# A change to a kernel

A Trainium2 kernel in raw Bass. Each change is traced through the code before it is run; then its result is given, and at the end why.

## The inputs

From the reference program:

~~~python
D_MODEL = 2048
BATCH = 1
SEQ = 1024
DEPTH = 1
DEC_BATCH = 1
DEC_SEQ = 64
PAST_LEN = 1024
CHUNK = 64
WINDOW = 128
WIN_CHUNKS = WINDOW // CHUNK
HEAD_DIM = 64
N_Q_HEADS = 16
N_KV_HEADS = 4
GQA_GROUP = N_Q_HEADS // N_KV_HEADS
ATTN_WIDTH = N_Q_HEADS * HEAD_DIM
KV_WIDTH = N_KV_HEADS * HEAD_DIM
GLA_HEADS = 4
GLA_DK = 512
GLA_DV = 1024
GLA_HK = GLA_DK // GLA_HEADS
GLA_HV = GLA_DV // GLA_HEADS
GLA_RANK = 16
GLA_TAU = 16.0
NORM_EPS = 1e-6
IN_SIZES = (ATTN_WIDTH, KV_WIDTH, KV_WIDTH, ATTN_WIDTH,
            GLA_DK, GLA_DK, GLA_DV, GLA_DV, GLA_RANK, D_MODEL, D_MODEL)
IN_COLS = sum(IN_SIZES)
kernel_name = 'hybrid_swa_sink_gla_stream_step'
_drawn_inputs = setup_inputs
def setup_inputs(seed: int = 0) -> dict:
    key = jax.random.key(seed)
    ks = jax.random.split(key, 18)
    f32 = jnp.float32
    L = min(WINDOW, PAST_LEN)
    nrm = lambda k, shape: jax.random.normal(k, shape, f32)
    return {
        'x_prompt': nrm(ks[0], (BATCH, SEQ, D_MODEL)),
        'x_sample': nrm(ks[1], (DEC_BATCH, DEC_SEQ, D_MODEL)),
        'cache_k': nrm(ks[2], (DEPTH, DEC_BATCH, L, N_KV_HEADS, HEAD_DIM)),
        'cache_v': nrm(ks[3], (DEPTH, DEC_BATCH, L, N_KV_HEADS, HEAD_DIM)),
        'state_gla': nrm(ks[4], (DEPTH, DEC_BATCH, GLA_HEADS, GLA_HK, GLA_HV)),
        'norm_pre': 1.0 + 0.05 * nrm(ks[5], (DEPTH, D_MODEL)),
        'norm_post': 1.0 + 0.05 * nrm(ks[6], (DEPTH, D_MODEL)),
        'w_in': nrm(ks[7], (DEPTH, D_MODEL, IN_COLS)) * D_MODEL ** -0.5,
        'b_gate': 0.01 * nrm(ks[8], (DEPTH, 2 * D_MODEL)),
        'attn_sinks': 0.5 * nrm(ks[9], (DEPTH, N_Q_HEADS)),
        'w_forget_up': nrm(ks[10], (DEPTH, GLA_RANK, GLA_DK)) * GLA_RANK ** -0.5,
        'b_forget': 0.1 * nrm(ks[11], (DEPTH, GLA_DK)),
        'gla_norm': 1.0 + 0.05 * nrm(ks[12], (DEPTH, GLA_HV)),
        'w_branch_attn': nrm(ks[13], (DEPTH, ATTN_WIDTH, D_MODEL)) * ATTN_WIDTH ** -0.5,
        'w_branch_gla': nrm(ks[14], (DEPTH, GLA_DV, D_MODEL)) * GLA_DV ** -0.5,
        'w_out': nrm(ks[15], (DEPTH, D_MODEL, D_MODEL)) * D_MODEL ** -0.5,
    }
def setup_inputs(seed=0):
    import zlib
    import numpy as np
    out = dict(_drawn_inputs(seed))
    spreads = {}
    factors = {'b_gate': 8.0, 'attn_sinks': 8.0}
    for name, (base, spread) in spreads.items():
        noise = np.random.default_rng([zlib.crc32(name.encode()), seed]).standard_normal(out[name].shape)
        drawn = base * np.exp(spread * noise) if base else spread * noise
        out[name] = __import__('jax').numpy.asarray(drawn.astype(out[name].dtype))
    for name, factor in factors.items():
        out[name] = (out[name] * factor).astype(out[name].dtype)
    return out
~~~

## The kernel

This version passes the check below. Parts that the changes do not touch are left out, as marked.

~~~python
import concourse.bass as bass
from concourse import mybir
from contextlib import ExitStack
D_MODEL, SEQ, DEC, WINDOW = 2048, 1024, 64, 128
TOKENS = SEQ + DEC
HEADS, KV_HEADS, HEAD_DIM = 16, 4, 64
GROUP = HEADS // KV_HEADS
GLA_HEADS, GLA_DK, GLA_DV, RANK = 4, 128, 256, 16
TAU, EPS = 16.0, 1e-6
CHUNK = 64
P = 128
KT = D_MODEL // P
# ... lines 13 to 19 left out
N_P = 44
MIX_W = 2 * GAW
# ... lines 22 to 43 left out
N_IT = SEQ // P + 1
BLOCKS = 8
LEVELS = BLOCKS - 2
N_T = 15
STEPS = 26
MASKED = -1e30
# ... lines 50 to 56 stand in the diff
    if it is None:
        return [([], j) for j in range(halves)]
    joined = JOINED[:max(0, STEPS - halves)]
# ... lines 60 to 66 left out
def build_trunk(nc, xT, w_tiles, w_lr, w_up, norms, bgate, sinks, gnorm, kT_cache, v_cache, state_in,
# ... lines 68 to 72 left out
    AX = mybir.AxisListType
    p_dram = nc.dram_tensor("p_scratch", [N_P, P, TOKENS], f32).ap()
    g_dram = nc.dram_tensor("gate_scratch", [N_GATE, P, TOKENS], f32).ap()
# ... lines 76 to 79 left out
    with ExitStack() as ctx:
        def sb(name, shape, dt=f32, to=None):
            return (to or ctx).enter_context(nc.sbuf_tensor(name, shape, dt))
        def sem(name):
            return ctx.enter_context(nc.semaphore(name))
# ... lines 85 to 94 left out
        gn_sb = sb("gn_sb", [P, 2])
        gn_half = sb("gn_half", [P, 2])
        sink_sb = sb("sink_sb", [P, HEADS])
        nsink_sb = sb("nsink_sb", [P, HEADS])
        ident = sb("ident", [P, P])
        ones = sb("ones", [P, P])
# ... lines 101 to 122 left out
        with ExitStack() as ph:
            sb("uh_kept", [P, KT, GAW], f32r, ph)
# ... lines 125 to 131 stand in the diff
            th = sb("th", [P, 8, P], f32, ph)
            zs = sb("zs", [P, 8, P], f32, ph)
            v_prev = sb("v_prev", [P, KV_HEADS * HEAD_DIM], f32, ph)
            v_cur = sb("v_cur", [P, KV_HEADS * HEAD_DIM], f32, ph)
            s8 = sb("s8", [P, 2, 2, 2 * P], f32, ph)
            pb = sb("pb", [P, 2, 2, 2 * P], f32, ph)
# ... lines 138 to 146 left out
            vg = sb("vg", [P, GLA_HEADS * GLA_DV], f32, ph)
            ex = sb("ex", [P, 2, 2, BLOCKS, CHUNK], f32, ph)
            ebend = sb("ebend", [P, GLA_HEADS, 2], f32, ph)
            qb = sb("qb", [P, GLA_HEADS, 2, CHUNK], f32, ph)
            qe = sb("qe", [P, 2, 2, LEVELS, CHUNK], f32, ph)
            ke = sb("ke", [P, 2, 2, LEVELS, CHUNK], f32, ph)
# ... lines 153 to 172 stand in the diff
                bh[g] = sb(f"bh{g}", [P, KT, GW], f32r, ph)
                bl[g] = sb(f"bl{g}", [P, KT, GW], f32r, ph)
# ... lines 175 to 215 left out
        bank = [ctx.enter_context(nc.psum_tensor(f"bank{i}", [P, 512], f32)) for i in range(8)]
        s_const = sem("consts_loaded")
        s_cset = sem("consts_set")
# ... lines 219 to 283 left out
        s_clr = sem("attention_buffers_cleared")
# ... lines 285 to 293 left out
        s_tev = sem("transposes_evacuated")
        s_sc = sem("scores_done")
        s_a = sem("scores_biased")
# ... lines 297 to 305 left out
        s_oa = sem("attention_output_ready")
        s_oast = sem("attention_output_stored")
        s_e = sem("decay_sums_done")
        s_ex = sem("decay_exps_done")
        s_qk = sem("decayed_qk_ready")
        s_gs = sem("gla_scores_done")
# ... lines 312 to 325 stand in the diff
        s_og = sem("gla_output_ready")
        s_ogst = sem("gla_output_stored")
        s_vsh = sem("values_shifted")
        s_sst = sem("state_stored")
        s_sld = sem("state_loaded")
# ... lines 331 to 346 left out
        def ge(eng, s, value):
            if not isinstance(value, int) or value > 0:
                eng.wait_ge(s, value)
# ... lines 350 to 380 left out
        block = ctx.enter_context(nc.Block())
        @block.sync
        def _(sp):
# ... lines 384 to 427 left out
            def store_mix(n):
                i, a = n % MIX_PAIRS, MIX_GROUPS[n // MIX_PAIRS] * MIX_W
                if i < N_P // 2:
                    sp.wait_ge(s_cm, 3 * n + 3)
                    dst = p_dram[2 * i:2 * i + 2, :, a:a + MIX_W]
                else:
                    sp.wait_ge(s_mth, tanh_pairs(n + 1))
                    dst = g_dram[2 * i - N_P:2 * i - N_P + 2, :, a:a + MIX_W]
# ... lines 436 to 509 left out
            def store_attention(it, nq=P):
                sp.wait_ge(s_oa, 2 * it + 2)
                settle(sp)
                sp.dma_start(o_dram[0:HK, :, tokens(it, nq)].rearrange("t p n -> p t n"), ob[:, :, 0:nq]).then_inc(s_oast, 16)
            def store_gla(it, nq=P):
                sp.wait_ge(s_og, 2 * it + 2)
# ... lines 516 to 523 left out
            sp.wait_ge(s_plo, MIX_Q)
            load_w(PASS_GATE, 1, ROW_LATE)
# ... lines 526 to 532 stand in the diff
            recent = SEQ - WINDOW
            for dst, src in ((k_prompt, p_dram[T_K:T_K + 2, :, recent:SEQ]), (v_prompt, p_dram[T_V:T_V + 2, :, recent:SEQ]),
# ... lines 535 to 537 left out
                sp.dma_start(dst, src).then_inc(s_kv, 16)
# ... lines 539 to 554 left out
            def attend(it, p, m0, count, nxt=True, again=None, fresh=False):
                nq = DEC if isinstance(it, int) and it == N_IT - 1 else P
                if it is None:
                    store_gla(N_IT - 1, DEC)
                    sp.dma_start(state_sample.rearrange("h d v -> d h v"), st[:, 1]).then_inc(s_sst, 16)
                for steps, j in weave(SUBS * count, it):
# ... lines 561 to 579 left out
                    for s in steps:
# ... lines 581 to 583 left out
                        if s == 3 and isinstance(it, int) and it == N_IT - 1:
                            sp.wait_ge(s_su, 8 * it)
                            sp.dma_start(state_prompt.rearrange("h d v -> d h v"), st[:, 0]).then_inc(s_sst, 16)
                            sp.wait_ge(s_sst, 16)
                            sp.dma_start(st[:, 0], state_in.rearrange("h d v -> d h v")).then_inc(s_sld, 16)
# ... lines 589 to 673 left out
            for g in (1, 2):
                def pair(i):
# ... lines 676 to 706 left out
        def _(act):
# ... lines 708 to 763 left out
            for n in range(MIX):
                for q in range(N_Q):
# ... lines 766 to 779 left out
                    if 0 <= t < N_Q:
                        act.wait_ge(s_tld[t % 2], 16 * (t // 2) + 16)
                        act.activation(tok_hi[t], tok_raw[t], ACT.Copy).then_inc(s_thi, 1)
# ... lines 783 to 792 left out
                    if q == 4 and 0 <= b < len(FORGET):
                        act.wait_ge(s_labs, b + 1)
                        act.activation(fexp[0:nq, 0:i1 - i0], fexp[0:nq, 0:i1 - i0], ACT.Exp, scale=-1.0).then_inc(s_lexp, 1)
# ... lines 796 to 802 left out
            def step(s, it, nq, kts, nch):
                lo, hi = kts[0] * P, P + nq
                nk = (P, nq)
                first = isinstance(it, int) and it == 0
                final = isinstance(it, int) and it == N_IT - 1
                if s == 0:
                    ge(act, s_pv, 4 * it)
                    if not first and not final:
                        act.activation(v_prev[:], v_cur[:], ACT.Copy).then_inc(s_vsh, 1)
                        act.wait_ge(s_vsh, it)
                    act.wait_ge(s_pt, N_T * it + 1)
                    act.activation(v_cur[0:nq], bank[2][0:nq, 0:256], ACT.Copy).then_inc(s_tev, 1)
                if 2 <= s < 10:
                    u = s - 2
                    act.wait_ge(s_pt, N_T * it + 2 + u)
# ... lines 818 to 824 left out
                    i.then_inc(s_tev, 1)
                if s < 8:
# ... lines 827 to 829 left out
                    for i in range(2):
                        act.activation(pb[0:nq, u % 2, i, lo:hi], s8[0:nq, u % 2, i, lo:hi], ACT.Exp,
                                       bias=nm[0:nq, u % 2, i:i + 1], scale=HEAD_DIM ** -0.5,
                                       accum_out=rsum[0:nq, u % 2, i:i + 1])
                    act.activation(esink[0:nq, u % 2], snm[0:nq, u % 2], ACT.Exp).then_inc(s_ep, 1)
                if s == 3:
                    act.wait_ge(s_qa, 16 * it + 16)
                    ge(act, s_z2, it)
                    act.activation(th[:, :, 0:nq], qa[:, 10:18, 0:nq], ACT.Tanh, scale=0.5).then_inc(s_tz, 1)
# ... lines 839 to 845 stand in the diff
                if s in (9, 11, 13, 15):
                    hh = (s - 9) // 2
                    ge(act, s_qk, 4 * it + hh - 1)
                    for c in range(nch):
                        act.wait_ge(s_e, 8 * it + nch * hh + c + 1)
                        act.activation(ex[:, hh % 2, c], bank[c][:, :].rearrange("p (b t) -> p b t", t=CHUNK),
                                       ACT.Exp).then_inc(s_ex, 1)
                if s in (10, 12):
                    half = (s - 10) // 2
                    act.wait_ge(s_pt, N_T * it + (10, 12)[half])
                    act.activation(vg[0:nq, half * 512:half * 512 + 512], bank[2][0:nq, :], ACT.Copy).then_inc(s_tev, 1)
# ... lines 857 to 873 stand in the diff
                    act.activation(th[:, :, 0:nq], gl[:, 16:24, 0:nq], ACT.Tanh, scale=0.5).then_inc(s_tg, 1)
            def remake(p, pieces, unit):
                for j in pieces:
# ... lines 877 to 880 left out
                    for q in range(2):
                        i = act.activation(uh0[:, 2 * j + q, :], xa_slot[slot][:, q], ACT.Copy, scale=pre(2 * j + q))
                    i.then_inc(s_uhi, 1)
            def gate_tanh(unit, m):
# ... lines 885 to 887 left out
                act.activation(stage2[:, slot * GAW:(slot + 1) * GAW], stage[:, slot * GAW:(slot + 1) * GAW], ACT.Tanh,
                               bias=bg_half[:, N_EARLY + m:N_EARLY + m + 1], scale=0.5).then_inc(s_th, 1)
# ... lines 890 to 896 left out
            def attend(it, p, m0, count, nxt=True, again=None, fresh=False):
                kts, nch, nq = shape_of(it)
# ... lines 899 to 939 left out
            def tile(g, m, r):
# ... lines 941 to 949 left out
                act.activation(out_sb[g][:, bass.ds(m, 1), 0:GRP[g][1]], bank[r][:, 0:GRP[g][1]].unsqueeze(1),
                               ACT.Copy).then_inc(s_oev2, 1)
            for m in range(KT):
                tile(0, m, m % 2)
            for g in (1, 2):
                def pair(i):
# ... lines 956 to 960 left out
                pair(KT // 2 - 1)
        @block.gpsimd
        def _(pool):
# ... lines 964 to 967 left out
            def roots(n, count):
                pool.wait_ge(s_rst, 2 * n + 2)
# ... lines 970 to 976 stand in the diff
                pool.wait_ge(s_x[3], 16 * (j + 1) + 16)
# ... lines 978 to 981 left out
                pool.tensor_tensor(held_sq, held_x, held_x, ALU.mult).then_inc(s_ssq, 1)
                pool.wait_ge(s_ssq, 3 * j + 2)
                for kh in range(2):
                    pool.tensor_tensor(ssq[:], ssq[:], held_sq[:, kh], ALU.add).then_inc(s_ssq, 1)
                    if kh == 0:
                        pool.wait_ge(s_ssq, 3 * j + 3)
# ... lines 988 to 994 stand in the diff
                gla_roots(it)
            gla_roots(N_IT - 1, DEC)
# ... lines 997 to 999 left out
            for k in range(1, KT, 2):
# ... lines 1001 to 1003 left out
                pool.tensor_tensor(out_sb[2][:, k, 0:w], out_sb[2][:, k, 0:w], x_last[:, k, 0:w], ALU.add).then_inc(s_add[1], 1)
        @block.vector
        def _(dve):
# ... lines 1007 to 1016 left out
            dve.memset(ones[:], 1.0).then_inc(s_cset, 1)
# ... lines 1018 to 1029 left out
            def sum_weights(n, which):
                if n == MIX:
                    return
                if which == 1:
                    dve.wait_ge(s_wr[2], 16 * n + 16)
                    dve.wait_ge(s_wr[3], 16 * n + 16)
                    dve.tensor_tensor(s1_w, a21, a22, ALU.add).then_inc(s_sum, 1)
# ... lines 1037 to 1045 left out
            for j in range(HK):
# ... lines 1047 to 1051 left out
                if j % 2 == 1:
# ... lines 1053 to 1071 left out
                        lo_mix(0, 0)
                    if i == 1:
# ... lines 1074 to 1080 stand in the diff
                    dve.wait_ge(s_pset, 2)
                    dve.wait_ge(s_psq, KT)
# ... lines 1083 to 1085 left out
                dve.tensor_scalar(mean[:, 0:full], ps[:, 0:full], 1.0 / D_MODEL, EPS, ALU.mult, ALU.add).then_inc(s_rst, 1)
                dve.tensor_scalar(mean[0:rest, full:full + 1], ps[0:rest, full:full + 1], 1.0 / D_MODEL, EPS, ALU.mult, ALU.add).then_inc(s_rst, 1)
# ... lines 1088 to 1095 left out
            def spread(n, w, ps, out):
                dve.wait_ge(s_spread, n + 1)
                for b in range(-(-w // 512)):
                    t, size = b * 512, min(512, w - b * 512)
                    dve.tensor_copy(out[:, t:t + size], ps[b][:, 0:size]).then_inc(s_rstd, 1)
# ... lines 1101 to 1107 left out
            for n in range(MIX):
# ... lines 1109 to 1112 left out
                if n > 0:
                    before = MIX_GROUPS[(n - 1) // MIX_PAIRS] * MIX_W + GAW
                    dve.wait_ge(s_mp, N_Q * n)
                    dve.tensor_tensor(c12, u2_buf, c_ps, ALU.add).then_inc(s_post, 1)
                    dve.wait_ge(s_post, taken(n - 1, 6))
                    dve.tensor_tensor(c12, c12, rstd[:, before:before + GAW], ALU.mult).then_inc(s_cm, 1)
# ... lines 1119 to 1124 left out
                if 0 <= b < len(FORGET):
# ... lines 1126 to 1129 left out
                    dve.scalar_tensor_tensor(out=fmin[0:nq, 0:i1 - i0], in0=fexp[0:nq, 0:i1 - i0], scalar=-1.0 / TAU, in1=fmin[0:nq, 0:i1 - i0],
                                             op0=ALU.mult, op1=ALU.add).then_inc(s_la, 1)
# ... lines 1132 to 1138 left out
                dve.tensor_tensor(u2_buf, s1_buf[n % 2], b_ps, ALU.add).then_inc(s_post, 1)
# ... lines 1140 to 1206 left out
                if n == MIX - 1:
                    dve.wait_ge(s_dist, 16)
                    for h in range(HEADS):
                        dve.tensor_scalar(bias[:, h], dist_sb[:], -alibi_slope(h) * HEAD_DIM ** 0.5, None, ALU.mult).then_inc(s_bias, 1)
            dve.wait_ge(s_mp, MIX_Q)
            last = MIX_GROUPS[-1] * MIX_W + GAW
            dve.tensor_tensor(c12, u2_buf, c_ps, ALU.add).then_inc(s_post, 1)
            lo_w(PASS_GATE, 0)
            dve.wait_ge(s_post, taken(MIX - 1, 6))
            dve.tensor_tensor(c12, c12, rstd[:, last:last + GAW], ALU.mult).then_inc(s_cm, 1)
            lo_w(PASS_GATE, 1)
            dve.wait_ge(s_bias, HEADS)
            def step(s, it, nq, kts, nch):
                lo, hi = kts[0] * P, P + nq
                first = isinstance(it, int) and it == 0
                final = isinstance(it, int) and it == N_IT - 1
                def silu_twice(s_tanh, src, done):
                    dve.wait_ge(s_tanh, it + 1)
                    dve.scalar_tensor_tensor(out=zs[:, :, 0:nq], in0=th[:, :, 0:nq], scalar=1.0, in1=src,
                                             op0=ALU.add, op1=ALU.mult).then_inc(done, 1)
                if 1 <= s < 9:
                    u = s - 1
                    dve.wait_ge(s_ep, 8 * it + u + 1)
                    dve.tensor_tensor(den[0:nq, u % 2], rsum[0:nq, u % 2], esink[0:nq, u % 2], ALU.add).then_inc(s_den, 1)
# ... lines 1231 to 1237 left out
                if s < 8:
# ... lines 1239 to 1245 left out
                    for i in range(2):
                        ins = dve.tensor_tensor_reduce(
                            out=s8[0:nq, u % 2, i, lo:hi], in0=bank[u % 2][0:nq, :].rearrange("p (i k) -> p i k", i=2)[:, i, lo:hi],
                            in1=bias[0:nq, h0 + i, lo:hi], scale=1.0, scalar=-3e38, op0=ALU.add, op1=ALU.max,
                            accum_out=m8[0:nq, u % 2, i:i + 1])
                    ins.then_inc(s_a, 1)
                    dve.wait_ge(s_a, 8 * it + u + 1)
                    dve.scalar_tensor_tensor(out=nm[0:nq, u % 2], in0=m8[0:nq, u % 2], scalar=-HEAD_DIM ** -0.5,
                                             in1=nsink_sb[0:nq, h0:h0 + 2], op0=ALU.mult, op1=ALU.min).then_inc(s_nm, 1)
                    dve.wait_ge(s_nm, 8 * it + u + 1)
                    dve.tensor_tensor(snm[0:nq, u % 2], nm[0:nq, u % 2], sink_sb[0:nq, h0:h0 + 2], ALU.add).then_inc(s_snm, 1)
                if s == 5:
                    silu_twice(s_tz, qa[:, 10:18, 0:nq], s_zs)
                if s in (7, 11):
# ... lines 1260 to 1263 left out
                    dve.scalar_tensor_tensor(out=ob[:, 4 * tt:4 * tt + 4, 0:nq],
                                             in0=bank[3][:, :].rearrange("p (j q) -> p j q", j=GROUP)[:, :, 0:nq],
                                             scalar=0.5, in1=zs[:, 4 * tt:4 * tt + 4, 0:nq],
                                             op0=ALU.mult, op1=ALU.mult).then_inc(s_oa, 1)
                if s == 8:
                    dve.wait_ge(s_lch, it + 1)
                    dve.tensor_tensor(lac_lo[0:nq], lac[0:nq], lac_hi[0:nq].bitcast(f32), ALU.subtract).then_inc(s_lcl, 1)
                if s in (10, 12, 14, 16):
# ... lines 1272 to 1278 stand in the diff
                    q, k = (gl[:, t + hh, 0:nq].rearrange("p (c t) -> p c t", t=CHUNK) for t in (0, 4))
                    wide = [P, nch, LEVELS, CHUNK]
                    dve.tensor_copy(ebend[:, hh, 0:nch].unsqueeze(2), e[:, :, 0, CHUNK - 1:CHUNK])
                    dve.tensor_tensor(qb[:, hh, 0:nch], e[:, :, 0], q, ALU.mult)
                    dve.tensor_tensor(kend[:, hh % 2, 0:nch], e[:, :, 7], k, ALU.mult)
                    dve.tensor_tensor(qe[:, hh % 2, 0:nch], e[:, :, 1:7], q.unsqueeze(2).to_broadcast(wide), ALU.mult)
                    dve.tensor_tensor(ke[:, hh % 2, 0:nch], e[:, :, 1:7], k.unsqueeze(2).to_broadcast(wide), ALU.mult).then_inc(s_qk, 1)
                if s in (11, 13, 15, 17):
                    hh = (s - 11) // 2
                    dve.wait_ge(s_gs, 4 * it + hh + 1)
# ... lines 1289 to 1343 stand in the diff
                    dve.wait_ge(s_uhi, NX + X_AGAIN * (p - 1) + j + 1)
                    for q in range(2):
                        k = 2 * j + q
                        i = dve.scalar_tensor_tensor(out=ul0[:, k, :], in0=xa_slot[j % XA_SLOTS][:, q], scalar=pre(k),
                                                     in1=uh0[:, k, :].bitcast(f32), op0=ALU.mult, op1=ALU.subtract)
                    i.then_inc(s_ulo, 1)
            def scale_gate(unit, p, m):
# ... lines 1351 to 1357 left out
                dve.tensor_tensor(stage[:, slot * GAW:(slot + 1) * GAW], bank[6 + slot][:, 0:GAW],
                                  rows[:, p * GAW:(p + 1) * GAW] if isinstance(p, int) else rows[:, bass.ds(p * GAW, GAW)],
                                  ALU.mult).then_inc(s_gz, 1)
# ... lines 1361 to 1367 left out
            def attend(it, p, m0, count, nxt=True, again=None, fresh=False):
                kts, nch, nq = shape_of(it)
# ... lines 1370 to 1400 left out
            def weigh(m, c):
# ... lines 1402 to 1404 left out
                dve.scalar_tensor_tensor(out=ya[:, a:a + w], in0=gate[:, 0, a:a + w], scalar=1.0, in1=bank[c][:, 0:w],
                                         op0=ALU.add, op1=ALU.mult).then_inc(s_ya, 1)
# ... lines 1407 to 1464 left out
            for g in range(3):
                w = GRP[g][1]
                def tile(m, r):
# ... lines 1468 to 1485 left out
                    src = out_sb[g][:, bass.ds(m, 1), 0:w]
# ... lines 1487 to 1514 left out
        def _(pe):
# ... lines 1516 to 1600 left out
            def step(s, it, nq, kts, nch):
                nk = (P, nq)
                first = isinstance(it, int) and it == 0
                final = isinstance(it, int) and it == N_IT - 1
                if s == 0:
# ... lines 1606 to 1610 left out
                    pe.wait_ge(s_kw, 16 * it + (32 if final else 16))
                if 2 <= s < 10:
                    u = s - 2
                    pe.wait_ge(s_pr, 8 * it + u + 1)
                    pe.wait_ge(s_tev, N_T * it + 1 + u)
                    dst = bank[2][:, :].rearrange("p (k i q) -> p k i q", k=2, i=2)
                    for kt in kts:
                        for i in range(2):
                            ins = pe.transpose(dst[0:nk[kt], kt, i, 0:nq], pb[0:nq, u % 2, i, kt * P:kt * P + nk[kt]], ident[0:nq, 0:nq])
                    ins.then_inc(s_pt, 1)
                if s in (0, 2, 4, 6):
                    tile, _ = tiles(s)
# ... lines 1623 to 1629 stand in the diff
                        for half in range(2):
                            r = slice(half * HEAD_DIM, (half + 1) * HEAD_DIM)
                            ins = pe.matmul(bank[half][0:nq, :].rearrange("p (i k) -> p i k", i=2)[:, i, c0:P + nq],
                                            qa[r, tile + i, 0:nq], kw[r, tile // 4, c0:P + nq], start=True, stop=True)
                            if i == 1:
                                ins.then_inc(s_sc, 1)
                if s in (6, 10):
# ... lines 1637 to 1643 stand in the diff
                        pe.wait_ge(s_oa, 2 * it + 1)
                    for kt in kts:
# ... lines 1646 to 1653 left out
                if s in (9, 11, 13, 15):
                    hh = (s - 9) // 2
                    if hh == 0:
                        pe.wait_ge(s_lcl, it + 1)
# ... lines 1658 to 1670 stand in the diff
                    pe.wait_ge(s_tev, N_T * it + (9, 11)[half])
                    for i in range(4):
                        ins = pe.transpose(bank[2][0:nq, i * P:(i + 1) * P], gl[:, 8 + 4 * half + i, 0:nq], ident[:])
                    ins.then_inc(s_pt, 1)
                if s in (11, 13, 15, 17):
# ... lines 1676 to 1681 stand in the diff
                            k, q = (ke[:, hh % 2, c, l], qe[:, hh % 2, c, l]) if l < LEVELS else (gl[:, 4 + hh, r], gl[:, hh, r])
                            ins = pe.matmul(bank[4][r, l * CHUNK:(l + 1) * CHUNK], k, q, start=True, stop=True)
# ... lines 1684 to 1742 stand in the diff
                    start = isinstance(it, int) and (it, j) == (0, 0)
                    if not start:
                        for s in steps:
                            step(s, it, nq, kts, nch)
# ... lines 1747 to 1754 left out
                    products(bank[6 + m % 2], h, uh0, ul0, GAW, s_mg, h == 0, h == 1, range(sub * HK // 2, sub * HK // 2 + HK // 2))
                    if start:
# ... lines 1757 to 1763 stand in the diff
                    pe.wait_ge(s_wlo, 2 * (m + PASS_BRANCH) + h + 1)
                    for g in range(3):
# ... lines 1766 to 1774 left out
            for g in range(3):
                def pair(i):
# ... lines 1777 to 1814 left out
def constants():
    import numpy as np
    ident = np.eye(P, dtype=np.float32)
    q, k = np.arange(P)[:, None], np.arange(2 * P)[None, :]
    seen = (k // CHUNK - q // CHUNK >= 0) & (k // CHUNK - q // CHUNK <= WINDOW // CHUNK)
    dist = np.where(seen, np.abs(q + WINDOW - k), -MASKED).astype(np.float32)
    s, t = np.arange(CHUNK)[:, None], np.arange(CHUNK)[None, :]
    decay = [(s <= t)]
    mask = []
    for w in (32, 16, 8, 4, 2, 1):
        ref = t // (2 * w) * 2 * w + w - 1
        right = t // w % 2 == 1
        decay.append(np.where(right, (s > ref) & (s <= t), (s > t) & (s <= ref)))
        mask.append((s // (2 * w) == t // (2 * w)) & (s // w % 2 == 0) & right)
    decay.append(s > t)
# ... lines 1830 to 1838 stand in the diff
    import concourse.bacc as bacc
    from concourse.bass_utils import run_bass_kernel_spmd
    asc = np.ascontiguousarray
    x = np.concatenate([np.asarray(x_prompt)[0], np.asarray(x_sample)[0]], 0)
    w = np.asarray(w_in)[0]
    cut = np.cumsum([0, 1024, 256, 256, 1024, 512, 512, 1024, 1024, 16, 2048, 2048])
    part = {n: w[:, cut[i]:cut[i + 1]] for i, n in enumerate(("q", "k", "v", "za", "gq", "gk", "gv", "zg", "lr", "ga", "gg"))}
    order = np.arange(HEADS * HEAD_DIM).reshape(2, 2, GROUP, HEAD_DIM).transpose(0, 2, 1, 3).reshape(-1)
# ... lines 1847 to 1853 left out
    ident, dist, decay, mask = constants()
    def per_partition(a):
        return asc(a.reshape(-1, P).T)
    ins = {
        "xT": asc(x.T),
        "w_tiles": w_tiles,
        "w_lr": asc(part["lr"].reshape(KT, P, RANK).transpose(1, 0, 2)),
        "w_up": np.concatenate([up, up, np.asarray(b_forget)[0][None], np.zeros((P - 2 * RANK - 1, up.shape[1]), up.dtype)], 0),
        "norms": asc(np.stack([per_partition(np.asarray(norm_pre)[0]), per_partition(np.asarray(norm_post)[0])], 1)),
# ... lines 1863 to 1887 left out
~~~

## The check

Each version is built for the chip and then run in the instruction-level simulator with its race detector on. The run must end, and the outputs must be finite and agree with the reference within bounds. A version can fail by a data race, a semaphore race, a deadlock, NaN or inf, wrong values, a read of memory that it has not written, or a refusal by the build. The simulator fills memory that was never written with NaN and refuses most reads of bytes that still belong to an earlier tile.

## Change 1, to the kernel above

~~~diff
--- before.py
+++ after.py
@@ -50,7 +50,7 @@
 ALONE = 3
 WITH_LAST = (5, 5, 3)
 JOINED = (19, 21, 25, 23)
-LATE = (18, 19, 20, 21, 25)
+LATE = (25,)
 def alibi_slope(h):
     return 2.0 ** (-8.0 * (h + 1) / HEADS)
 def weave(halves, it):
@@ -125,7 +125,7 @@
             sb("ul_kept", [P, KT, GAW], f32r, ph)
             bias = sb("bias", [P, HEADS, 2 * P], f32, ph)
             mask = sb("mask", [P, 7, CHUNK], f32, ph)
-            decay = sb("decay", [P, 2, BLOCKS * CHUNK], f32r, ph)
+            decay = sb("decay", [P, BLOCKS * CHUNK], f32r, ph)
             lac = sb("lac", [P, 512], f32, ph)
             lac_hi = sb("lac_hi", [P, 512], f32r, ph)
             lac_lo = sb("lac_lo", [P, 512], f32r, ph)
@@ -153,20 +153,19 @@
             kend = sb("kend", [P, 2, 2, CHUNK], f32, ph)
             tm = sb("tm", [P, 7, CHUNK], f32, ph)
             gsc = sb("gsc", [P, GLA_HEADS, 2, CHUNK], f32, ph)
-            kt_tok = sb("kt_tok", [P, 2, GLA_HEADS, GLA_DK], f32, ph)
+            kt_tok = sb("kt_tok", [P, GLA_HEADS, GLA_DK], f32, ph)
             gmean = sb("gmean", [P, GLA_HEADS], f32, ph)
             groot = sb("groot", [P, GLA_HEADS], f32, ph)
-            gdiag = sb("gdiag", [P, GLA_HEADS, P], f32, ph)
             gl = sb("gl", [P, 24, P], f32, ph)
-            sb("early_gap", [P, 596], f32, ph)
+            sb("early_gap", [P, 596 + 1536], f32, ph)
             qa = sb("qa", [P, 18, P], f32, ph)
             kw = sb("kw", [P, 2, 2 * P], f32, ph)
             st = sb("st", [P, 2, GLA_HEADS, GLA_DV], f32, ph)
             dist_sb = sb("dist", [P, 2 * P], f32, ph)
-        os_ = s8[:].rearrange("p u i k -> p (u i k)").rearrange("p (a b q) -> p a b q", a=GLA_HEADS, b=2)
-        sq = pb[:].rearrange("p u i k -> p (u i k)").rearrange("p (a b q) -> p a b q", a=GLA_HEADS, b=2)
+        os_ = s8[:].rearrange("p u i k -> p (u i k)").rearrange("p (a v) -> p a v", a=GLA_HEADS)
+        sq = pb[:].rearrange("p u i k -> p (u i k)").rearrange("p (a v) -> p a v", a=GLA_HEADS)
         ex_flat = ex[:].rearrange("p a b l t -> p (a b l t)")
-        decay_raw = ex_flat[:, 512:1536].rearrange("p (c n) -> p c n", c=2)
+        decay_raw = ex_flat[:, 512:1024]
         with ExitStack() as ph:
             bh, bl = [None] * 3, [None] * 3
             for g in (2, 0, 1):
@@ -312,14 +311,13 @@
         s_gm = sem("gla_scores_masked")
         s_gr = sem("gla_scores_ready")
         s_o = sem("gla_output_products_done")
-        s_oev = sem("gla_output_evacuated")
+        s_oev = sem("gla_outputs_squared")
         s_ds = sem("state_product_done")
         s_su = sem("state_updated")
-        s_rm = sem("gla_square_sums_done")
         s_var = sem("gla_mean_squares_ready")
         s_gpw = sem("gla_roots_ready")
-        s_gdg = sem("gla_root_diagonals_ready")
-        s_rb = sem("gla_roots_spread")
+        s_ot = sem("gla_output_transposed")
+        s_gt = sem("gla_levels_added")
         s_t1 = sem("gla_output_scaled")
         s_z2 = sem("gla_gate_silu")
         s_tg = sem("gla_gate_tanh")
@@ -526,7 +524,7 @@
             load_w(PASS_GATE + 1, 0, ROW_LATE + 1)
             store_mix(MIX - 1)
             sp.wait_ge(s_mp, MIX_Q)
-            for dst, src in ((decay_raw, decay_c.rearrange("p (c n) -> p c n", c=2)), (mask[:], mask_c.rearrange("p (l t) -> p l t", l=7))):
+            for dst, src in ((decay_raw, decay_c), (mask[:], mask_c.rearrange("p (l t) -> p l t", l=7))):
                 sp.dma_start(dst, src).then_inc(s_bc, 16)
             sp.wait_ge(s_st, 16 * MIX)
             load_gla(0)
@@ -839,7 +837,6 @@
                 if s == 7 and first:
                     act.wait_ge(s_bc, 32)
                     act.activation(decay[:], decay_raw, ACT.Copy).then_inc(s_dcy, 1)
-                    act.wait_ge(s_clr, 3)
                 if s == 8:
                     act.wait_ge(s_lac, 16 * it + 16)
                     act.activation(lac_hi[0:nq], lac[0:nq], ACT.Copy).then_inc(s_lch, 1)
@@ -857,17 +854,22 @@
                 if s in (11, 13, 15, 17):
                     hh = (s - 11) // 2
                     act.wait_ge(s_pt, N_T * it + (11, 13, 14, 15)[hh])
-                    for c in range(nch):
-                        r = slice(c * CHUNK, (c + 1) * CHUNK)
-                        i = act.activation(kt_tok[r, c, hh], bank[2][r, 0:GLA_DK], ACT.Copy)
-                    i.then_inc(s_tev, 1)
+                    act.activation(kt_tok[0:nq, hh], bank[2][0:nq, 0:GLA_DK], ACT.Copy).then_inc(s_tev, 1)
                 if s in (17, 21):
                     pair = (s - 17) // 4
-                    act.wait_ge(s_o, 4 * it + nch * (pair + 1))
-                    ps = bank[(3, 0)[pair]][:, :].rearrange("p (a b t) -> p a b t", a=2, b=2)[:, :, :, 0:nq]
-                    a = slice(2 * pair, 2 * pair + 2)
-                    act.activation(os_[:, a, :, 0:nq], ps, ACT.Copy, scale=GLA_DK ** -0.5)
-                    act.activation(sq[:, a, :, 0:nq], ps, ACT.Square, scale=GLA_DK ** -0.5).then_inc(s_oev, 1)
+                    act.wait_ge(s_o, 8 * it + 2 * nch * (pair + 1))
+                    ps = bank[(3, 0)[pair]][0:nq, :].rearrange("p (i v) -> p i v", i=2)
+                    for i in range(2):
+                        hh = 2 * pair + i
+                        ins = act.activation(sq[0:nq, hh], ps[:, i], ACT.Square, scale=(GLA_DK * GLA_DV) ** -0.5,
+                                             accum_out=gmean[0:nq, hh:hh + 1])
+                    ins.then_inc(s_oev, 1)
+                if s == 23:
+                    act.wait_ge(s_gpw, it + 1)
+                    for hh in range(GLA_HEADS):
+                        ps = bank[(3, 0)[hh // 2]][0:nq, :].rearrange("p (i v) -> p i v", i=2)
+                        ins = act.activation(os_[0:nq, hh], ps[:, hh % 2], ACT.Copy, scale=groot[0:nq, hh:hh + 1])
+                    ins.then_inc(s_t1, 1)
                 if s == 19:
                     act.wait_ge(s_gl, 16 * it + 16)
                     act.wait_ge(s_zs, it + 1)
@@ -970,7 +972,7 @@
                 pool.tensor_tensor(root[:, 0:count], mean[:, 0:count], minus_half[:].to_broadcast([P, count]), ALU.pow).then_inc(s_rsp, 1)
             def gla_roots(it, nq=P):
                 pool.wait_ge(s_var, it + 1)
-                ge(pool, s_gdg, it)
+                ge(pool, s_t1, it)
                 pool.tensor_tensor(groot[0:nq], gmean[0:nq], minus_half[0:nq].to_broadcast([nq, GLA_HEADS]), ALU.pow).then_inc(s_gpw, 1)
             roots(0, 5)
             for j in range(HK):
@@ -988,7 +990,6 @@
             roots(1, 5)
             pool.wait_ge(s_mp, MIX_Q)
             pool.memset(st[:, 0], 0.0).then_inc(s_clr, 1)
-            pool.memset(kt_tok[:], 0.0).then_inc(s_clr, 1)
             pool.memset(gsc[:], 0.0).then_inc(s_clr, 1)
             gla_roots(0)
             with pool.Fori(1, N_IT - 1) as it:
@@ -1074,7 +1075,7 @@
                         lo_mix(0, 1)
             dve.wait_ge(s_const, 16 * 4)
             dve.tensor_scalar(bg_half[:], bg_sb[:], 0.5, None, ALU.mult).then_inc(s_cset, 1)
-            dve.tensor_scalar(gn_half[:], gn_sb[:], 0.5, None, ALU.mult).then_inc(s_cset, 1)
+            dve.tensor_scalar(gn_half[:], gn_sb[:], 0.5 * GLA_DK ** -0.5, None, ALU.mult).then_inc(s_cset, 1)
             dve.tensor_scalar(nsink_sb[:], sink_sb[:], -1.0, None, ALU.mult).then_inc(s_cset, 1)
             def mean_squares(n, w, ps):
                 if n == 0:
@@ -1272,7 +1273,7 @@
                     hh = (s - 10) // 2
                     dve.wait_ge(s_ex, 8 * it + nch * (hh + 1))
                     ge(dve, s_pt, N_T * it + ((0, 0, 11, 13)[hh]))
-                    ge(dve, s_o, 4 * it)
+                    ge(dve, s_o, 8 * it)
                     if hh == 0:
                         dve.wait_ge(s_gl, 16 * it + 16)
                     e = ex[:, hh % 2, 0:nch]
@@ -1289,55 +1290,47 @@
                     ge(dve, s_gr, 4 * it + hh)
                     if first and hh == 0:
                         dve.wait_ge(s_bc, 32)
-                        dve.wait_ge(s_clr, 3)
+                        dve.wait_ge(s_clr, 2)
                     dve.tensor_tensor(tm[0:nq], bank[4][0:nq, 0:7 * CHUNK].rearrange("p (l t) -> p l t", l=7),
                                       mask[0:nq], ALU.mult).then_inc(s_gm, 1)
                     dve.wait_ge(s_gm, 4 * it + hh + 1)
+                    dve.tensor_tensor(tm[0:nq, 0:3], tm[0:nq, 0:3], tm[0:nq, 3:6], ALU.add).then_inc(s_gt, 1)
+                    dve.wait_ge(s_gt, 8 * it + 2 * hh + 1)
+                    dve.tensor_tensor(tm[0:nq, 0:2], tm[0:nq, 0:2], tm[0:nq, 2:7:4], ALU.add).then_inc(s_gt, 1)
+                    dve.wait_ge(s_gt, 8 * it + 2 * hh + 2)
                     for c in range(nch):
                         r = slice(c * CHUNK, (c + 1) * CHUNK)
-                        ins = dve.tensor_reduce(gsc[r, hh, c], tm[r].rearrange("p l t -> p t l"), AX.X, ALU.add)
+                        ins = dve.tensor_tensor(gsc[r, hh, c], tm[r, 0], tm[r, 1], ALU.add)
                     ins.then_inc(s_gr, 1)
-                if s in ((14, 16, 18, 20) if nch == 2 else (14, 18)):
-                    pair, c = (s - 14) // 4, (s - 14) // 2 % 2
-                    n = nch * pair + c
-                    if final and pair == 0:
+                if s in (13, 15, 17, 19):
+                    hh = (s - 13) // 2
+                    if final and hh == 0:
                         dve.wait_ge(s_sld, 16)
-                    dve.wait_ge(s_ds, 4 * it + n + 1)
-                    ge(dve, s_o, 4 * it + (n if c else 0))
-                    ge(dve, s_su, 8 * it + 2 * n)
-                    if first and n == 0:
-                        dve.wait_ge(s_clr, 3)
-                    for i in range(2):
-                        hh = 2 * pair + i
+                    dve.wait_ge(s_ds, 4 * it + hh + 1)
+                    if first and hh == 0:
+                        dve.wait_ge(s_clr, 2)
+                    for c in range(nch):
+                        if c == 1:
+                            dve.wait_ge(s_su, 8 * it + 2 * hh + 1)
+                            dve.wait_ge(s_o, 8 * it + 2 * hh + 1)
                         dve.scalar_tensor_tensor(
                             out=st[:, 1 - c, hh], in0=st[:, c, hh], scalar=ebend[:, hh, c:c + 1],
-                            in1=bank[5][:, :].rearrange("p (i v) -> p i v", i=2)[:, i],
+                            in1=bank[5][:, :].rearrange("p (c v) -> p c v", c=2)[:, c],
                             op0=ALU.mult, op1=ALU.add).then_inc(s_su, 1)
                 if s == 19:
                     silu_twice(s_tg, gl[:, 16:24, 0:nq], s_z2)
                 if s == 22:
-                    dve.wait_ge(s_rm, it + 1)
-                    ge(dve, s_gpw, it)
-                    dve.tensor_scalar(gmean[0:nq], bank[5][0:nq, 0:GLA_HEADS], 1.0 / GLA_DV, EPS, ALU.mult, ALU.add).then_inc(s_var, 1)
-                if s == 23:
-                    dve.wait_ge(s_gpw, it + 1)
-                    ge(dve, s_rb, it)
-                    for hh in range(GLA_HEADS):
-                        ins = dve.tensor_scalar(gdiag[0:nq, hh], ident[0:nq], groot[0:nq, hh:hh + 1], None, ALU.mult)
-                    ins.then_inc(s_gdg, 1)
-                if s == 24:
-                    dve.wait_ge(s_rb, it + 1)
-                    ps = bank[1][:, :].rearrange("p (a q) -> p a q", a=GLA_HEADS)[:, :, 0:nq]
-                    dve.tensor_tensor(os_[:, :, :, 0:nq], os_[:, :, :, 0:nq],
-                                      ps.unsqueeze(2).to_broadcast([P, GLA_HEADS, 2, nq]), ALU.mult).then_inc(s_t1, 1)
+                    dve.wait_ge(s_oev, 2 * it + 2)
+                    dve.tensor_scalar(gmean[0:nq], gmean[0:nq], 1.0, EPS, ALU.mult, ALU.add).then_inc(s_var, 1)
                 if s == 25:
-                    dve.wait_ge(s_t1, it + 1)
+                    dve.wait_ge(s_ot, it + 1)
                     dve.wait_ge(s_z2, it + 1)
                     dve.wait_ge(s_oast, 16 * it + 16)
                     for vh in range(2):
                         dve.scalar_tensor_tensor(out=ob[:, :, 0:nq].rearrange("p (a b) q -> p a b q", b=2)[:, :, vh],
                                                  in0=zs[:, :, 0:nq].rearrange("p (a b) q -> p a b q", b=2)[:, :, vh],
-                                                 scalar=gn_half[:, vh:vh + 1], in1=os_[:, :, vh, 0:nq],
+                                                 scalar=gn_half[:, vh:vh + 1],
+                                                 in1=bank[4 + vh][:, :].rearrange("p (a q) -> p a q", a=GLA_HEADS)[:, :, 0:nq],
                                                  op0=ALU.mult, op1=ALU.mult).then_inc(s_og, 1)
             def remake(p, pieces):
                 for j in pieces:
@@ -1623,7 +1616,6 @@
                     if s >= 2:
                         pe.wait_ge(s_a, 8 * it + s)
                     else:
-                        ge(pe, s_oev, 2 * it)
                         ge(pe, s_t1, it)
                     c0 = kts[0] * P
                     for i in range(2):
@@ -1637,7 +1629,7 @@
                     tt = (s - 6) // 4
                     pe.wait_ge(s_tev, N_T * it + 5 + 4 * tt)
                     if tt == 0:
-                        ge(pe, s_oev, 2 * it)
+                        ge(pe, s_t1, it)
                         if final:
                             pe.wait_ge(s_vp, 16)
                     else:
@@ -1658,13 +1650,16 @@
                         if first:
                             pe.wait_ge(s_dcy, 1)
                     d = slice(hh * GLA_DK, (hh + 1) * GLA_DK)
+                    if hh == 0:
+                        pe.wait_ge(s_a, 8 * it + 8)
+                    else:
+                        pe.wait_ge(s_ex, 8 * it + nch * hh)
                     for c in range(nch):
-                        if hh == 0:
-                            pe.wait_ge(s_a, 8 * it + 7 + c)
-                        else:
-                            pe.wait_ge(s_ex, 8 * it + nch * (hh - 1) + c + 1)
-                        pe.matmul(bank[c][:, :], lac_hi[0:nq, d], decay[0:nq, c], start=True, stop=False)
-                        pe.matmul(bank[c][:, :], lac_lo[0:nq, d], decay[0:nq, c], start=False, stop=True).then_inc(s_e, 1)
+                        r = slice(c * CHUNK, (c + 1) * CHUNK)
+                        pe.matmul(bank[c][:, :], lac_hi[r, d], decay[r], start=True, stop=False)
+                    for c in range(nch):
+                        r = slice(c * CHUNK, (c + 1) * CHUNK)
+                        pe.matmul(bank[c][:, :], lac_lo[r, d], decay[r], start=False, stop=True).then_inc(s_e, 1)
                 if s in (10, 12):
                     half = (s - 10) // 2
                     pe.wait_ge(s_gl, 16 * it + 16)
@@ -1676,6 +1671,8 @@
                     hh = (s - 11) // 2
                     pe.wait_ge(s_qk, 4 * it + hh + 1)
                     ge(pe, s_gm, 4 * it + hh)
+                    if hh == 0:
+                        ge(pe, s_og, 2 * it)
                     for l in range(LEVELS + 1):
                         for c in range(nch):
                             r = slice(c * CHUNK, (c + 1) * CHUNK)
@@ -1684,59 +1681,44 @@
                     ins.then_inc(s_gs, 1)
                     pe.wait_ge(s_tev, N_T * it + (10, 12, 13, 14)[hh])
                     pe.transpose(bank[2][0:nq, 0:GLA_DK], kend[:, hh % 2, 0:nch].rearrange("p c t -> p (c t)"), ident[:]).then_inc(s_pt, 1)
-                if s in ((14, 16, 18, 20) if nch == 2 else (14, 18)):
-                    pair, c = (s - 14) // 4, (s - 14) // 2 % 2
-                    n = nch * pair + c
-                    b = (3, 0)[pair]
-                    dst = bank[b][:, :].rearrange("p (a b t) -> p a b t", a=2, b=2)
-                    if c == 0:
-                        pe.wait_ge(s_gr, 4 * it + 2 * pair + 2)
-                        pe.wait_ge(s_tev, N_T * it + (13, 15)[pair])
-                        if pair == 0:
-                            pe.wait_ge(s_oa, 2 * it + 2)
-                            if final:
-                                pe.wait_ge(s_sld, 16)
-                            elif first:
-                                pe.wait_ge(s_clr, 3)
-                            else:
-                                ge(pe, s_su, 8 * it)
-                        else:
-                            pe.wait_ge(s_ex, 8 * it + 4 * nch)
-                        for i in range(2):
-                            hh = 2 * pair + i
-                            for vh in range(2):
-                                v0 = hh * GLA_DV + vh * P
-                                pe.matmul(dst[:, i, vh, 0:nq], vg[0:nq, v0:v0 + P],
-                                          gsc[0:nq, hh, 0:nch].rearrange("p c t -> p (c t)"),
-                                          start=i == 0 and vh == 0, stop=False, skip_group_check=True)
-                    else:
-                        pe.wait_ge(s_su, 8 * it + 2 * n)
-                    for i in range(2):
-                        hh = 2 * pair + i
-                        for vh in range(2):
-                            ins = pe.matmul(dst[:, i, vh, c * CHUNK:(c + 1) * CHUNK], st[:, c, hh, vh * P:(vh + 1) * P], qb[:, hh, c],
-                                            start=False, stop=True, skip_group_check=True)
-                    ins.then_inc(s_o, 1)
-                    if n == 0:
-                        ge(pe, s_var, it)
-                    else:
-                        pe.wait_ge(s_su, 8 * it + 2 * n)
-                    for i in range(2):
-                        hh = 2 * pair + i
-                        ins = pe.matmul(bank[5][:, i * GLA_DV:(i + 1) * GLA_DV], kt_tok[0:nq, c, hh],
-                                        vg[0:nq, hh * GLA_DV:(hh + 1) * GLA_DV], start=True, stop=True)
+                if s in (13, 15, 17, 19):
+                    hh = (s - 13) // 2
+                    v = slice(hh * GLA_DV, (hh + 1) * GLA_DV)
+                    dst = bank[(3, 0)[hh // 2]][:, :].rearrange("p (i v) -> p i v", i=2)[:, hh % 2]
+                    pe.wait_ge(s_tev, N_T * it + (11, 13, 14, 15)[hh])
+                    if hh == 0:
+                        if final:
+                            pe.wait_ge(s_sld, 16)
+                        elif first:
+                            pe.wait_ge(s_clr, 2)
+                        ge(pe, s_og, 2 * it)
+                    ge(pe, s_su, 8 * it + nch * hh)
+                    for c in range(nch):
+                        r = slice(c * CHUNK, (c + 1) * CHUNK)
+                        ins = pe.matmul(bank[5][:, c * GLA_DV:(c + 1) * GLA_DV], kt_tok[r, hh], vg[r, v], start=True, stop=True, skip_group_check=True)
                     ins.then_inc(s_ds, 1)
-                if s == 22:
-                    pe.wait_ge(s_oev, 2 * it + 2)
+                    pe.wait_ge(s_gr, 4 * it + hh + 1)
+                    if hh == 0:
+                        pe.wait_ge(s_oa, 2 * it + 2)
+                    if hh == 2:
+                        pe.wait_ge(s_ex, 8 * it + 4 * nch)
+                    pe.matmul(dst[0:nq], gsc[0:nq, hh, 0:nch].rearrange("p c t -> p (c t)"), vg[0:nq, v],
+                              start=hh % 2 == 0, stop=False, skip_group_check=True)
+                    pe.matmul(dst[0:CHUNK], qb[:, hh, 0], st[:, 0, hh], start=False, stop=True, skip_group_check=True).then_inc(s_o, 1)
+                if s in (14, 16, 18, 20) and nch == 2:
+                    hh = (s - 14) // 2
+                    dst = bank[(3, 0)[hh // 2]][:, :].rearrange("p (i v) -> p i v", i=2)[:, hh % 2]
+                    pe.wait_ge(s_su, 8 * it + 2 * hh + 1)
+                    pe.matmul(dst[CHUNK:P], qb[:, hh, 1], st[:, 1, hh], start=False, stop=True, skip_group_check=True).then_inc(s_o, 1)
+                if s == 24:
+                    pe.wait_ge(s_t1, it + 1)
+                    pe.wait_ge(s_gm, 4 * it + 4)
                     pe.wait_ge(s_su, 8 * it + 4 * nch)
-                    for hh in range(GLA_HEADS):
-                        for vh in range(2):
-                            ins = pe.matmul(bank[5][0:nq, hh:hh + 1], sq[:, hh, vh, 0:nq], ones[:, 0:1], start=vh == 0, stop=vh == 1)
-                    ins.then_inc(s_rm, 1)
-                if s == 24:
-                    pe.wait_ge(s_gdg, it + 1)
-                    pe.matmul(bank[1][:, :].rearrange("p (a q) -> p a q", a=GLA_HEADS)[:, :, 0:nq], ones[0:nq, :], gdiag[0:nq, :, 0:nq],
-                              start=True, stop=True).then_inc(s_rb, 1)
+                    for vh in range(2):
+                        dst = bank[4 + vh][:, :].rearrange("p (a q) -> p a q", a=GLA_HEADS)
+                        for hh in range(GLA_HEADS):
+                            ins = pe.transpose(dst[:, hh, 0:nq], os_[0:nq, hh, vh * P:(vh + 1) * P], ident[0:nq, 0:nq])
+                    ins.then_inc(s_ot, 1)
             def attend(it, p, m0, count, nxt=True, again=None, fresh=False):
                 kts, nch, nq = shape_of(it)
                 for steps, j in weave(SUBS * count, it):
@@ -1757,7 +1739,7 @@
                         for s in steps:
                             step(s, it, nq, kts, nch)
             sequence(pe, attend)
-            pe.wait_ge(s_t1, N_IT)
+            pe.wait_ge(s_og, 2 * N_IT)
             pe.wait_ge(s_su, 8 * (N_IT - 1) + 4)
             def branch(m):
                 for h in range(2):
@@ -1830,9 +1812,7 @@
     mask.append(s == t)
     decay = np.concatenate(decay, 1).astype(np.float32)
     mask = np.concatenate(mask, 1).astype(np.float32)
-    none = np.zeros_like(decay)
-    decay = np.block([[decay, none], [none, decay]])
-    return ident, dist, decay, np.concatenate([mask, mask], 0)
+    return ident, dist, np.concatenate([decay, decay], 0), np.concatenate([mask, mask], 0)
 def kernel(x_prompt, x_sample, cache_k, cache_v, state_gla, norm_pre, norm_post, w_in, b_gate,
            attn_sinks, w_forget_up, b_forget, gla_norm, w_branch_attn, w_branch_gla, w_out):
     import numpy as np
~~~

### Trace

**Step 1. Hunks.**
- `LATE` becomes `(25,)`.
- `decay` becomes [P, 512]; `kt_tok` loses its chunk axis; `gdiag` goes; `early_gap` gains 1536.
- `os_`, `sq` become token-major [P, 4, 256]; `decay_raw` is 512 wide, with its DMA.
- New semaphores: `s_ot`, `s_gt`.
- ACT: `s_clr` wait removed; one `kt_tok` copy; Square with `accum_out=gmean`; step 23 scales banks 3/0 into `os_`.
- Pool: waits on `s_t1`; `kt_tok` memset removed.
- DVE: `gn_half` scale; `s_o` is 8 per trip; add tree on `tm`; per-head state update; step 22 in place; step 25 reads banks 4, 5.
- PE: `s_t1` waits; decay matmuls per chunk; bank 5 state products with row slices; outputs in banks 3/0; step 24 transposes; tail waits on `s_og`.
- Host: `decay` stacked twice.

**Step 2. Space.** Floats freed: `decay` 512, `kt_tok` 512, `gdiag` 512, total 1536. This equals the growth of `early_gap`, so later addresses are unchanged.

**Step 3. `s_o` counts.** Full trip: one increment at each of 13, 15, 17, 19 and 14, 16, 18, 20, so 8.
- ACT pair 0 waits 8it+4, met at PE step 16; pair 1 waits 8it+8, met at step 20.
- Last trip (it=8, nch=1): 4 increments from 64; the waits are 66 and 68. Both are reached.
- DVE `c == 1` waits 8it+2hh+1, the step-13 product that reads `st[:, 0, hh]`, before overwriting it.

The counts agree.

**Step 4. `s_su` and the state.** PE step 13+2hh waits `8*it + nch*hh`, meaning DVE has read the previous head's bank 5 (it=3, hh=2: 28). PE step 14 waits 8it+2hh+1 for `st[:, 1, hh]`. The next trip's write of `st[:, 1, hh]` follows `s_ds` from a later matmul, and the Trainium skill's page "TensorE: Matmul & The Clock Gate" states that matmuls end in program order. Last trip: 68, matching `8 * (N_IT - 1) + 4`. The SP store at `s_su >= 64` still matches.

**Step 5. `s_gt`, `tm`.** Two increments per head, 8 per trip, in every trip shape.
- The first add gives l0+l3, l1+l4, l2+l5.
- `2:7:4` selects 2 and 6, so tm0 = l0+l3+l2+l5 and tm1 = l1+l4+l6.
- The final sum covers all seven levels, and each read-after-write has its wait.

The off-diagonal blocks of `gsc` stay zero from the memset; `s_clr` now totals 2 on the printed lines, and the waits say 2.

**Step 6. Values.** `gsc[s, (c t)]` as stationary against `vg[s, v]` gives [t, v]; `qb[d, t]` against `st[d, v]` adds the carried part. The Square scale gives Σo²/(DK·DV), the mean square of o/√DK. `os_` = o·root, and the missing DK^-0.5 sits in `gn_half`.

Written-bits in bank 3: hh=0 uses `start=True`, clearing the bank's bits and setting columns 0:256; hh=1 with `start=False` overwrites 256:512, then the `qb` products add. The arithmetic matches the old form.

**Step 7. Banks 3 and 0 between engines.** ACT step 17 reads bank 3 after `s_o` 8it+4; PE then writes only bank 0 and 5. Step 23 reads both banks; the next PE writes to bank 0 (s=0) and bank 3 (s=6) wait `s_t1 >= it`. Bank 1 was last read at exps covered by `s_ex` 8it+4nch. `os_` aliases `s8`: the DVE score write of the next trip needs `s_sc`, issued by a matmul after the step-24 transposes, provided step 24 precedes step 0. The `weave` body is left out.

**Step 8. Banks 4 and 5 at steps 24, 25.** The transposes wait `s_gm` 4it+4 and `s_su` 8it+4nch, the last DVE reads. DVE reads them in step 25 of the same trip, and PE steps 11 and 13 of the next trip wait `s_og >= 2*it`. Step 25 needs `s_ot`, `s_z2`, `s_oast` of its own trip, all earlier, so no cycle arises on the printed lines. Where `LATE` places step 25 against step 5's `zs` write is left out.

**Step 9. `gmean`, `groot`.** ACT step 17 of trip it+1 follows ACT's own `s_gpw >= it+1` wait at step 23, so Pool's read is complete. DVE step 22 waits `s_oev` 2it+2, attached to the last Square with its accumulator output, the same arrangement as a completion signal on the producing instruction. Pool rewrites `groot` after `s_t1 >= it`. The chain is closed by these three waits and Pool's wait on `s_var`.

**Step 10. Decay matmuls as row tiles.** `lac_hi[r, d]` and `decay[r]` start at partition 0 for c=0 and 64 for c=1, with K=64: two row tiles. They write `bank[0]` and `bank[1]`, different banks. ACT reads `bank[0]` after `s_e` 8it+2hh+1 while c=1 writes only bank 1. The tightened waits (`s_a` 8it+8, `s_ex` 8it+nch·hh) free both banks first. No shared bank occurs here.

**Step 11. Do the state products share a bank across row tiles?** The loop is:
`pe.matmul(bank[5][:, c * GLA_DV:(c + 1) * GLA_DV], kt_tok[r, hh], vg[r, v], start=True, stop=True, skip_group_check=True)`.
- it=0, hh=0, c=0: operands on partitions 0:64, output bank 5, partitions 0:128, columns 0:256.
- c=1: operands on partitions 64:128, output bank 5, partitions 0:128, columns 256:512.
- The start partition of the operands sets the row tile, so these are tiles at rows 0 and 64.
- Both write all four quadrants of bank 5, back to back. No wait lies between them; only the last carries `then_inc(s_ds, 1)`.

The Trainium skill's page "PSUM — Partial Sum Buffer" says different row tiles must not access one bank at the same time and software must synchronise them; it measured a collision error from 4 fp32 columns up, and here there are 256. In-order start and end does not help, because different row groups run overlapped. `skip_group_check` concerns accumulation groups and adds no ordering. The old code avoided this with full-K `kt_tok[0:nq, c, hh]`, zero-padded by the memset now removed. This is an unordered pair of writes in one bank, on every full trip.

**Step 12. Neighbours.** The following `gsc` matmul goes to bank 3, not 5. `dst[CHUNK:P]` starts at partition 64, a column tile with full K=128, so it is no row-tile pair. `kt_tok[0:nq, hh]` is fully written by ACT before `s_tev` (11, 13, 14, 15). `vg` columns for hh=0 come with evacuation 10 and for hh=2 with 12, both below the waited counts.

**Step 13. Weighing.** Counts, values and cross-engine bank handovers close on printed waits. The one open fault is the pair of row-tile writes into bank 5, reached at trip 0, step 13, independent of schedule, before any later risk from the `LATE` reordering. The forecast is a PSUM bank conflict reported as a data race.

Verdict before the run: it fails with a data race (chance of passing: 17 in 100).

### Result

The version failed with a data race.

~~~text
PsumBankConflict: PSUM bank conflict (core 0): PE WRITE(bank5) and the earlier PE WRITE(bank5) both use PSUM bank 5, partitions 0-31, and nothing orders them: the earlier instruction is PE instruction #10625 and engine PE is only synchronized with PE instructions through #10581. PSUM collision: two Tensor Engine matmuls from different row tiles (stationary operands at SBUF partitions 0 and 64, tiling mode 64x128) write the same PSUM bank quadrant (partitions 0-127 and 0-127) without ordering. The PE array runs different row tiles of one tiling mode concurrently; on trn2 this is NRT error 1004 (PSUM_COLLISION) at 4 or more fp32 columns per matmul and silently wrong sums at 1-2 columns.
Prior Instruction I-24019 :  PE Matmult wait:S[attention_buffers_cleared]>=2 out=[dt.float32@bank5_set:[[512, 128], [1, 256]]] in=[dt.float32@vg_set:[[1024, 64], [1, 256]], dt.float32@kt_tok_set:[[512, 64], [1, 128]]] start_tensor_calc=True stop_tensor_calc=True tile_size=(64, 128) tile_position=(0, 0) 
Current Instruction I-24020 :  PE Matmult out=[dt.float32@bank5_set+256:[[512, 128], [1, 256]]] in=[dt.float32@vg_set+65536:[[1024, 64], [1, 256]], dt.float32@kt_tok_set+32768:[[512, 64], [1, 128]]] start_tensor_calc=True stop_tensor_calc=True tile_size=(64, 128) tile_position=(64, 0)  update:S[state_product_done]++1
~~~

## Trying a fix

Step 11 found it: PE Matmults I-24019 and I-24020, stationary at `kt_tok` partitions 0 and 64, both write bank 5 on partitions 0-127. PE is synchronized only through #10581, before #10625. The second needs the first's completion; `kt_tok`, banks and zero padding can stay.

~~~diff
--- before.py
+++ after.py
@@ -314,4 +314,5 @@
         s_oev = sem("gla_outputs_squared")
         s_ds = sem("state_product_done")
+        s_dc = sem("first_chunk_state_product_done")
         s_su = sem("state_updated")
         s_var = sem("gla_mean_squares_ready")
@@ -1695,4 +1696,7 @@
                     ge(pe, s_su, 8 * it + nch * hh)
                     for c in range(nch):
+                        if c == 1:
+                            ins.then_inc(s_dc, 1)
+                            pe.wait_ge(s_dc, 4 * it + hh + 1)
                         r = slice(c * CHUNK, (c + 1) * CHUNK)
                         ins = pe.matmul(bank[5][:, c * GLA_DV:(c + 1) * GLA_DV], kt_tok[r, hh], vg[r, v], start=True, stop=True, skip_group_check=True)
~~~

The c=0 matmul now raises `s_dc` and PE waits before c=1, at 4it+hh+1: four increments per full trip, 32 after trip 7, none in the one-chunk last trip. Between heads the `s_su` wait already orders bank 5. PE waits only on its earlier instruction, so no cycle arises. Three semaphores went and three now come. The omitted `weave` body and the new placement of steps 18 to 21 remain the main risk of a hidden second fault. Chance of passing: 66 in 100.

The patched version passed the check.

The run confirms that ordering the two row tiles suffices for the check and that no second fault it detects was hidden behind them; it was not run on a chip. The patch cures the fault: TensorE starts the second product only when the first has completed. It gives up the overlap of the two products and keeps every line of the change. The decay matmuls need no such wait, as each row tile has its own bank.

## Why change 1 failed

The rule is in the message and in the Trainium skill's page "PSUM — Partial Sum Buffer": different row tiles must not write one bank at once, and disjoint columns do not help. The earlier kernel was protected by its zero-padded full operand, which always started at partition 0; a wait on `s_su` also stood between the state products of its two chunks. A chip would be harmed: each of these matmuls exceeds that page's 4-column threshold for error 1004 (not run on a chip).

The trace in hindsight. Step 11 decided it, and step 13 placed it correctly at trip 0. One clause of step 7 is false: after `s_o` reaches 8it+4, TensorE writes more than banks 0 and 5, since its step 17 also writes the GLA scores into `bank[4]` and the `kend` transpose into `bank[2]`. Neither is bank 3, so the conclusion of that step stands. Steps 7 and 8 rested on the left-out body of `weave`, step 5 on the printed increments of `s_clr`, and step 9 on an argument by likeness for the accumulator write into `gmean`. The failing run stopped at the bank conflict and settled none of these. The patched version keeps all those lines and adds only a semaphore and a wait, so its pass supports these conclusions as far as the check reaches, without showing the left-out lines.

To carry over. When a change slices matmul operands by partition range (here K = 64 at partitions 0 and 64), list the output bank and quadrants of each row tile. Different row tiles of one tiling mode that write the same quadrant of one bank need a wait or an explicit drain between them, unless one of them takes another bank or quadrant or the operands of both start at the same partition; and a newly borrowed bank needs waits on the other engines that use the same quadrants of it, where existing waits do not already order them.
